# A change to a kernel

A Trainium2 kernel in raw Bass. Each change is traced through the code before it is run; then its result is given, and at the end why.

## The inputs

From the reference program:

~~~python
D_MODEL = 1024
BATCH = 1
SEQ = 512
DEPTH = 2
N_MIXERS = 2
HEAD_DIM_A = 64
DIL_GROUPS = ((128, 1), (512, 4), (2048, 16))
HEADS_PER_GROUP_A = 6
N_HEADS_A = HEADS_PER_GROUP_A * len(DIL_GROUPS)
WIDTH_A = N_HEADS_A * HEAD_DIM_A
N_BUCKETS = 32
T5_MAX_DISTANCE = 1024
N_HEADS_B = 16
QK_NOPE_DIM = 64
QK_ROPE_DIM = 32
V_HEAD_DIM = 64
Q_LORA_RANK = 256
KV_LORA_RANK = 128
WIDTH_B = N_HEADS_B * V_HEAD_DIM
IN_B = Q_LORA_RANK + KV_LORA_RANK + QK_ROPE_DIM + WIDTH_B
ROPE_THETA = 10000.0
Q_BLOCK = 128
DEPTH_A = (DEPTH + N_MIXERS - 1) // N_MIXERS
DEPTH_B = DEPTH // N_MIXERS
DEEPNORM_ALPHA = (2.0 * DEPTH) ** 0.25
DEEPNORM_BETA = (8.0 * DEPTH) ** -0.25
LN_EPS = 1e-5
RMS_EPS = 1e-6
NEG_INF = -1e30
N_META = 16
D_RNN = D_MODEL
LRU_HEADS = 16
LRU_HEAD_DIM = D_RNN // LRU_HEADS
CONV_A = 4
LRU_C = 8.0
D_CONV = D_MODEL
CONV_B = 3
N_GROUPS = 4
EXPERTS_PER_GROUP = 8
N_EXPERTS = N_GROUPS * EXPERTS_PER_GROUP
TOP_K = 2
D_EXPERT = D_MODEL // 2
BLK = 128
def setup_inputs(seed=0):
    out = dict(first_inputs(seed))
    for name, value in second_inputs(seed + 1).items():
        if name != "x":
            out[name + "_2"] = value
    return out
def setup_inputs(seed=0):
    import zlib
    import numpy as np
    out = dict(_drawn_inputs(seed))
    spreads = {}
    factors = {'c': 2.848,
     'rel_bias': 8.0,
     'ada_b': 8.0,
     'a_w_in': 4.845,
     'a_w_out': 6.33,
     'b_w_in': 2.958,
     'b_q_norm': 8.0,
     'b_w_uq': 8.0,
     'b_kv_norm': 8.0,
     'b_w_out': 2.967,
     'lru_conv_b_2': 3.353,
     'lru_b_a_2': 41.419,
     'lru_b_i_2': 21.352,
     'moe_b_group_2': 5.532,
     'moe_b_expert_2': 17.858}
    for name, (base, spread) in spreads.items():
        noise = np.random.default_rng([zlib.crc32(name.encode()), seed]).standard_normal(out[name].shape)
        drawn = base * np.exp(spread * noise) if base else spread * noise
        out[name] = __import__('jax').numpy.asarray(drawn.astype(out[name].dtype))
    for name, factor in factors.items():
        out[name] = (out[name] * factor).astype(out[name].dtype)
    return out
~~~

## The kernel

This version passes the check below. Parts that the changes do not touch are left out, as marked.

~~~python
from contextlib import ExitStack
import numpy as np
import concourse.bass as bass
from concourse import mybir
F32 = mybir.dt.float32
BF16 = mybir.dt.bfloat16
I32 = mybir.dt.int32
U32 = mybir.dt.uint32
ALU = mybir.AluOpType
ACT = mybir.ActivationFunctionType
AX = mybir.AxisListType
P = 128
D = 1024
DC = D // P
S = 512
NT = S // P
META = 16
TM = META + S
# ... lines 19 to 33 left out
NE = 32
NG = 4
EPG = NE // NG
FE = 512
FC = FE // P
CAP = 64
# ... lines 40 to 45 stand in the diff
ALPHA = 4.0 ** 0.25
LN_EPS = 1e-5
RMS_EPS = 1e-6
# ... lines 49 to 57 left out
def constants():
# ... lines 59 to 75 left out
    rot = np.stack([np.concatenate([cos, cos]), np.concatenate([-sin, sin])], axis=1).astype(np.float32)
# ... lines 77 to 79 left out
def expert_stream(l):
    out = [("expert", l, (e, w)) for e in range(FIXED) for w in range(2)] + [("expert", l, (e, 2)) for e in range(FIXED)]
    for e in range(FIXED, NE):
        out += [("expert", l, (e, w)) for w in range(2)] + [("expert", l, (e - 1, 2))] * (e > FIXED)
# ... lines 84 to 102 left out
TURN = {k: n for n, k in enumerate(STREAM)}
def place_slabs():
    slot, use, prev, last, ring_at = [], [], [], {}, 0
    for n, (kind, l, _) in enumerate(STREAM):
        if kind == "expert":
            i = n - TURN[("expert", l, (0, 0))]
            cycle = [(ring_at + j) % RING for j in range(RING)] + list(range(RING, SLABS))
# ... lines 110 to 118 left out
assert 3 * NE % SLABS == 0
# ... lines 120 to 127 left out
HEAVY_AT = tuple(range(FIXED, FIXED + 4 * HEAVY, 4))
def expert_ranks():
    light = iter(range(HEAVY, NE - FIXED))
    return [NE - FIXED + s if s < FIXED else HEAVY_AT.index(s) if s in HEAVY_AT else next(light) for s in range(NE)]
RANK = expert_ranks()
# ... lines 133 to 138 stand in the diff
    j = []
    for i, t in enumerate(order):
        j += [f"{out}_{t}"] + ([f"router{l}_{order[i - 2]}"] if i > 1 else [])
    return j + [f"router{l}_{t}" for t in order[-2:]] + [f"ranks{l}", f"table{l}"]
# ... lines 143 to 169 left out
for _i, (_l, _s) in enumerate(LATE_MODS):
    FILL_A.setdefault(MOD_AT[_i], []).append(f"mod{_l}_{_s}")
# ... lines 172 to 178 left out
assert len(JOB) == len(JOBS)
UNITS_A = [(0, 2 * c + i, n) for c in range(GC) for n in range(NT) for i in range(2)] + \
# ... lines 181 to 187 left out
def build(nc, a, out):
    with ExitStack() as ctx:
        def sb(name, shape, dt=F32):
            return ctx.enter_context(nc.sbuf_tensor(name, shape, dt))
        def sem(name):
            return ctx.enter_context(nc.semaphore(name))
        ring = sb("ring", [P, RING * SLAB])
        arena = sb("arena", [P, 24576])
        lnp = sb("lnp", [P, 2, D])
        gate_b = sb("gate_b", [P, D])
        ident = sb("ident", [P, P])
        ones = sb("ones", [P, P])
        before = sb("before", [P, P], BF16)
# ... lines 201 to 207 left out
        expert_of = arena[:, 24528:24560]
        group_of = sb("group_of", [P, NE])
        negm = sb("negm", [P, GROUPS, NT, HPG])
        den = sb("den", [P, GROUPS, NT, HPG])
        nmax = sb("nmax", [P, 8])
# ... lines 213 to 218 stand in the diff
        over_i = sb("over_i", [1, NOVER + 1], I32)
        gates = sb("gates", [P, 2, 5])
        ps = ctx.enter_context(nc.psum_tensor("ps", [P, 8, 512], F32))
        def at(o, n):
            return arena[:, o:o + n]
        X = at(0, 5 * D).rearrange("p (t d) -> p t d", d=D)
        HT = at(5120, DC * TM).rearrange("p (c t) -> p c t", t=TM)
        R0 = 9344
# ... lines 227 to 231 left out
        pt_a = [at(4608, 512), at(R0 + 14592, 512), lnp[:, 1, 0:512], lnp[:, 1, 512:D]]
        x_first = at(qkv_at[1], NT * D).rearrange("p (t d) -> p t d", d=D)
# ... lines 234 to 239 left out
        rows_t = at(R0 + 12288, S)
        rows_s = at(R0 + 12800, S)
        vB = at(0, NT * D).rearrange("p (t f) -> p t f", f=D)
# ... lines 243 to 259 left out
        tB = at(R0 + 13732, TM)
        xcs = [at(R0 + 8192 + TM * i, TM) for i in range(2)]
        NC_ = S + 2
# ... lines 263 to 272 stand in the diff
        rw = at(R0 + 12288, 2 * DC * 36).rearrange("p (l c n) -> p l c n", l=2, c=DC)
        rb = at(R0 + 12864, 72).rearrange("p (l n) -> p l n", l=2)
        lg = at(R0 + 12936, 5 * 40).rearrange("p (t n) -> p t n", n=40)
# ... lines 276 to 289 left out
        need_i = at(23936 + NE * 6, NE).bitcast(I32)
        rank_i = at(24160, 5 * NE).bitcast(I32).rearrange("p (t n) -> p t n", n=NE)
        row_of = at(R0, 10).rearrange("p (t k) -> p t k", k=2)
# ... lines 293 to 299 stand in the diff
        ovt = at(R0 + 6656, NOVER * NE)[0:1].rearrange("p (j e) -> p j e", e=NE)
        column_no = at(R0 + 14976, P)
        block_no = at(R0 + 15104, NBLK)
        assign_no = at(R0 + 15160, 10)
        part_no = at(R0 + 15170, 1)
        ovf = at(RT + 1250, NOVER + 1)
# ... lines 306 to 315 left out
        x1_d = dram("x1_rows", [S, D])
        h_d = [dram(f"h_rows{l}", [(TM, S)[l], D]) for l in range(2)]
        ya_d = [dram(f"assignment_rows{l}", [2 * (TM, S)[l], D]) for l in range(2)]
# ... lines 319 to 323 left out
        consts_in, numbers_set, hot_ready = sem("consts_in"), sem("numbers_set"), sem("hot_ready")
# ... lines 325 to 344 left out
        fac_in, fac_exp = sem("fac_in"), sem("fac_exp")
        s_ready, root_ready = sem("s_ready"), sem("root_ready")
        lam_a, lam_b = sem("lam_a"), sem("lam_b")
# ... lines 348 to 354 stand in the diff
        zg_ready, gate_done = sem("zg_ready"), sem("gate_done")
        yo_sent = [sem(f"yo_sent{i}") for i in range(2)]
        yin_in = [sem(f"yin_in{t}") for t in range(5)]
        alpha_done, scale_ready = sem("alpha_done"), sem("scale_ready")
        comb_done = sem("comb_done")
        ov = [{n: sem(f"over_{n}{l}") for n in ("w", "x", "xt", "xc", "g", "t", "z", "hs", "tg", "h", "y", "yo", "out")}
# ... lines 361 to 367 left out
        def tokens(tile):
            return slice(0, META) if tile == 4 else slice(META + P * tile, META + P * (tile + 1))
# ... lines 370 to 376 left out
        def taken(eng, name):
            eng.wait_ge(proj_free[JOB[name] % 2], JOB[name] // 2 + 1)
# ... lines 379 to 384 stand in the diff
            eng.wait_ge(proj_done, JOB[name] + 1)
        def backwards(ap):
            dims = [list(x) for x in ap.ap]
            step, n = dims[-1]
            return bass.AP(ap.tensor, ap.offset + step * (n - 1), dims[:-1] + [[-step, n]])
        def spread(ap, at_dim, n):
            dims = [list(x) for x in ap.ap]
            return bass.AP(ap.tensor, ap.offset, dims[:at_dim] + [[0, n]] + dims[at_dim:])
# ... lines 393 to 405 left out
        def consumed(turn):
            kind, l, s = STREAM[turn]
            if kind == "expert":
                at_, w = s
                return (gate_done, gu_ready, y_ready)[w], NBS * l + BLOCKS_TO[at_]
            last = {
                "ada": lambda: f"mod{l}_{s}",
                "win_a": lambda: f"qkv{s[1]}_{(2, 5, 9)[s[0]]}" if s[0] < 3 else f"sgA_{3 * s[1] + 2}",
# ... lines 414 to 417 left out
                "lru_in": lambda: f"{'ux' if s > 1 else 'uy'}_{3 + 4 * (s % 2)}",
                "lru_out": lambda: "outC_3",
                "sc_in": lambda: f"{('bg', 'cg', 'cv')[s[0]]}_{3 + 4 * s[1]}",
# ... lines 421 to 423 left out
        def source(kind, l, s):
# ... lines 425 to 434 left out
            if kind == "win_b":
                lo = (0, 416, 928)[s]
                return cols_(a["b_w_in"][0], lo, (416, 512, 512)[s])
# ... lines 438 to 447 left out
            if kind == "sc_in":
                return cols_(a["sc_w_in_2"][0], D * s[0] + 512 * s[1], 512)
            return rows_(a["sc_w_out_2"][0], 512 * s, 512)
        def expert_source(l, e, w):
            t = a[("moe_w_gate_2", "moe_w_up_2", "moe_w_down_2")[w]][l]
            t = t[bass.ds(e, 1)] if not isinstance(e, int) else t[e:e + 1]
# ... lines 454 to 458 left out
        def expert_slab(turn, w):
            return shaped(turn, DC, FE) if w < 2 else shaped(turn, 2, 2 * D)
# ... lines 461 to 463 left out
        def _(sp):
# ... lines 465 to 469 left out
            def experts(l):
                chosen, first = {}, TURN[("expert", l, (0, 0))]
                for _, _, (at_, w) in expert_stream(l):
                    turn = TURN[("expert", l, (at_, w))]
                    if (at_, w) == (FIXED, 0):
                        sp.wait_ge(order_ready, l + 1)
                    if at_ < FIXED:
                        chosen[at_] = at_
                    elif w == 0:
                        chosen[at_] = sp.value_load(order_i[RANK[at_]:RANK[at_] + 1, 0:1], min_val=0, max_val=NE - 1)
                    if PREV[turn] is not None:
                        sp.wait_ge(*consumed(PREV[turn]))
                    if turn == first + RING:
                        done(sp, f"router{l}_3")
                    if turn == first + RING + 1:
                        sp.wait_ge(*((yT_ready, DC) if l == 0 else (comb_done, COMBINED[(3, 3)] + 1)))
                    sp.dma_start(expert_slab(turn, w), expert_source(l, chosen[at_], w)).then_inc(slab_landed[SLOT[turn]], 16)
                o, base = ov[l], TURN[("expert", l, (0, 0))]
                sp.wait_ge(y_ready, NBS * (l + 1))
                sp.wait_ge(route_ready, l + 1)
                n_over = sp.value_load(over_i[0:1, NOVER:NOVER + 1], min_val=0, max_val=NOVER)
                with sp.If(n_over > 0):
                    for j in range(NOVER):
                        with sp.If(n_over > j):
# ... lines 494 to 496 left out
                            for w in range(3):
                                sp.dma_start(expert_slab(base + w, w), expert_source(l, e, w)).then_inc(o["w"], 16)
# ... lines 499 to 516 left out
        def _(pe):
# ... lines 518 to 561 left out
            def router(l):
                def tile(t):
# ... lines 564 to 567 left out
                    b0, _ = begin(f"router{l}_{t}")
# ... lines 569 to 571 left out
            SPLIT = META + 3 * P
# ... lines 573 to 585 left out
            def feature_major(name, w, cols_, moving, m=P):
                lo = SPLIT if name in started else 0
# ... lines 588 to 605 left out
            def modulation(l, s):
                acc = slab(TURN[("ada", l, s)])[:, 0:512]
                pe.wait_ge(mod_sum, 6 * l + s + 1)
                b0, _ = begin(f"mod{l}_{s}")
# ... lines 610 to 619 left out
            b0, _ = begin("params")
            end(pe.transpose(b0[:, 0:NROWS], prow[0:NROWS, :], ident[0:NROWS, 0:NROWS]))
            b0, _ = begin("taps")
# ... lines 623 to 626 left out
            for g in range(3):
                b0, _ = begin(f"toep{g}")
# ... lines 629 to 634 left out
            def qkv(g, i):
# ... lines 636 to 644 left out
                else:
                    n = i - 6
                    b0, _ = begin(f"qkv{g}_{i}")
# ... lines 648 to 654 left out
            def rows_job(name):
                g = int(name[-1])
                pe.wait_ge(probs_ready, (24, 30, 36)[g])
                b0, _ = begin(name)
# ... lines 659 to 661 left out
            def scores_a(u):
# ... lines 663 to 669 left out
                lo, c = 64 * (h % 2), h // 2
# ... lines 671 to 679 left out
            def width_a(u):
                g, _, n = UNITS_A[u]
# ... lines 682 to 733 left out
            for c in range(9):
                b0, _ = begin(f"fac_{c}")
# ... lines 736 to 752 left out
            b0, _ = begin("rms0")
            end(product(b0, [(ones[:], sgB[:, 0, :]), (ones[:], sgB[:, 1, :])]))
            b0, _ = begin("rms1")
# ... lines 756 to 775 left out
            def qn_kn(h):
                b0, _ = begin(f"qn_{h}")
                end(product(b0[0:QW, :], [(wq[:, k, QW * h:QW * (h + 1)], latB[:, k, :]) for k in range(2)]))
                b0, _ = begin(f"kn_{h}")
# ... lines 780 to 784 left out
            def scores_b(u):
# ... lines 786 to 795 left out
                b = ps[:, 4 + U % 2, :]
                pe.matmul(b, qB[h % 4][0:QW, P * t:P * (t + 1)], kB[h % 4][0:QW, :], start=True, stop=True)\
                  .then_inc(scores_ready, 1)
            def pv_b(u):
# ... lines 800 to 805 left out
                o = ps[:, (7, 3)[pair % 2], P * t:P * (t + 1)]
# ... lines 807 to 828 left out
            parts_b = [(shaped(turns[k // 4], 4, D), k % 4) for k in range(DC)]
# ... lines 830 to 833 left out
            out_and_turn(2, 1, range(NT), lambda t: token_major(f"outB_{t}", t, lambda k: oT_b[:, k, P * t:P * (t + 1)],
                                                                [(shaped(turns[k // 4], 4, D), k % 4) for k in range(DC)]),
                         early=[(f"{n}_0", t, shaped(t, DC, 512), slice(0, P), BOTH)
                                for n, t in (("uy", TURN[("lru_in", 0, 0)]), ("ux", TURN[("lru_in", 0, 2)]))])
            ht_wait(pe, 2)
            def lru_gates(c):
                pe.wait_ge(bd_in[c % 2], 16 * 4 * (c // 2 + 1))
                pe.wait_ge(xc_ready, c + 1)
                for i, name in enumerate(("ra", "ri")):
                    b0, b1 = begin(f"{name}_{c}")
# ... lines 844 to 846 left out
            for c in range(DC):
                for s, name in ((c // 4, "uy"), (2 + c // 4, "ux")):
                    turn = TURN[("lru_in", 0, s)]
                    landed(pe, turn)
                    feature_major(f"{name}_{c}", shaped(turn, DC, 512), slice(P * (c % 4), P * (c % 4 + 1)), BOTH)
# ... lines 852 to 858 left out
            parts_c = [(shaped(turns[k // 4], 4, D), k % 4) for k in range(DC)]
# ... lines 860 to 862 left out
            out_and_turn(3, 2, (4, 0, 1, 2, 3), lambda t: token_major(f"outC_{t}", t, lambda k: yT[:, k, tokens(t)],
                                                                      [(shaped(turns[k // 4], 4, D), k % 4) for k in range(DC)]),
                         router(0), hold=True)
            def route(l):
                tiles = range(5 if l == 0 else 4)
                pe.wait_ge(onehot_ready, l + 1)
                b0, _ = begin(f"ranks{l}")
# ... lines 870 to 872 left out
                b0, _ = begin(f"table{l}")
                n = 2 * len(tiles)
                for i in range(n):
                    r = rows_of(i // 2)
# ... lines 877 to 885 stand in the diff
                    for i in range(2):
                        ins = pe.matmul(ps[CAP * i:CAP * (i + 1), bank_, 256 * j:256 * (j + 1)], rows_t[:, k, :],
                                        w[:, k, 256 * i:256 * (i + 1)], start=k == 0, stop=k == DC - 1)
                return ins
            def turn_hidden(src, bank_):
                for c in range(2):
                    ins = pe.transpose(ps[:, bank_, P * c:P * (c + 1)], src[:, c:256:2], ident[:])
                return ins
            def down(w, hidden, bank_):
                for k in range(FC):
                    for i in range(2):
                        o = D * (k % 2) + 512 * i
# ... lines 898 to 918 stand in the diff
                    pe.wait_ge(hb_ready, B - 1)
                pe.wait_ge(hs_ready, B + 1)
                turn_hidden(hs[B % 2], 4 + B % 2).then_inc(tg_ready, 1)
            def block_out(l, n):
                B = NBS * l + n
                td = TURN[("expert", l, (BLOCKS[n][0], 2))]
# ... lines 925 to 928 left out
                down(expert_slab(td, 2), hb[B % 2], 6 + B % 2).then_inc(y_ready, 1)
            def over_blocks(l):
                o, base = ov[l], TURN[("expert", l, (0, 0))]
                pe.wait_ge(route_ready, l + 1)
                n_over = pe.value_load(over_i[0:1, NOVER:NOVER + 1], min_val=0, max_val=NOVER)
                with pe.If(n_over > 0):
# ... lines 935 to 945 stand in the diff
                            down(expert_slab(base + 2, 2), hb[0], 6).then_inc(o["y"], 1)
                            pe.wait_ge(o["yo"], j + 1)
                        with pe.Else():
                            pe.nop()
                with pe.Else():
                    pe.nop()
# ... lines 952 to 966 stand in the diff
            route(0)
            experts(0)
# ... lines 969 to 971 left out
            start_early([(f"{n}_0", t, shaped(t, DC, 512), slice(0, P), HALVES)
# ... lines 973 to 975 left out
            for c in range(DC):
                for t, name in ((1, "cg"), (2, "cv"), (0, "bg")):
                    turn = TURN[("sc_in", 0, (t, c // 4))]
                    landed(pe, turn)
                    feature_major(f"{name}_{c}", shaped(turn, DC, 512), slice(P * (c % 4), P * (c % 4 + 1)),
# ... lines 981 to 986 left out
            out_and_turn(5, 4, range(NT), lambda t: token_major(f"outD_{t}", t, lambda k: zT[:, k, P * t:P * (t + 1)],
                                                                [(shaped(turns[k // 4], 4, D), k % 4) for k in range(DC)]),
# ... lines 989 to 991 left out
            assert count[0] == len(JOBS)
        GELU_C = float(np.sqrt(2.0 / np.pi))
        ztmp = at(R0 + 13056, D)
# ... lines 995 to 1000 left out
        def SENT(l, par):
            return 16 * ((NBS * (l + 1) + 1 - par) // 2)
        def halves(ap2):
            return ap2.rearrange("p (a b) -> p a b", a=2)
        def job_bank(name, n=512):
            return ps[:, bank(name), 0:n]
        def job_pair(name, n=512):
            return ps[:, bank(name):bank(name) + 2, 0:n]
# ... lines 1009 to 1015 left out
        def _(act):
# ... lines 1017 to 1036 left out
            def turn_copy(k, t):
# ... lines 1038 to 1041 left out
                if k >= 2:
                    ins = act.activation(HT[:, 0:4, tokens(t)], src[:, 0:4 * r].rearrange("p (c t) -> p c t", t=r), ACT.Copy)
# ... lines 1044 to 1087 left out
            def pt_copy(U, pT):
# ... lines 1089 to 1092 left out
                act.activation(pT[U % 4][:, 0:w], ps[:, (6, 1)[U % 2], 0:w], ACT.Copy).then_inc(pt_copied, 1)
            for i in range(10):
                qkv_out(0, i)
            for u in range(NUA + 1):
                if u < NUA:
# ... lines 1098 to 1104 left out
                    else:
                        for n in range(NT):
                            t = slice(P * n, P * (n + 1))
# ... lines 1108 to 1130 left out
            for i in range(4):
                act.activation(kB[i][NOPE:QW, :], krB[0:ROPE, :], ACT.Copy).then_inc(kr_ready, 1)
# ... lines 1133 to 1138 left out
            for t in range(NT):
                done(act, f"vB_{t}")
                free(act.activation(halves(vB[:, t, :]), job_pair(f"vB_{t}"), ACT.Copy), f"vB_{t}")
            def qn_kn_out(h):
                for name, dst, n in ((f"qn_{h}", qB[h % 4], QW), (f"kn_{h}", kB[h % 4], NOPE)):
# ... lines 1144 to 1146 left out
                    free(act.activation(dst[0:n, :], job_bank(name)[0:n, :], ACT.Copy), name)
# ... lines 1148 to 1151 left out
            for u in range(NUB + 2):
                if u < NUB:
# ... lines 1154 to 1156 left out
                    act.activation(scores_sb[U % 3], ps[:, 4 + U % 2, :], ACT.Exp, bias=nmax[:, 4 + U % 4:5 + U % 4],
# ... lines 1158 to 1177 left out
            for c in range(DC):
# ... lines 1179 to 1186 left out
                    act.wait_ge(xc_ready, c)
                free(act.activation(halves(upad[:, 3:TM + 3]), job_pair(f"ux_{c}", 264), ACT.Copy), f"ux_{c}")
                if c:
# ... lines 1190 to 1200 stand in the diff
                    act.wait_ge(hs_ready, B - 1)
                act.activation(zg[B % 2], ps[:, 2 + B % 2, 0:256], ACT.Tanh, scale=0.5).then_inc(tanh_ready, 1)
            def yo_copy(B):
                act.wait_ge(y_ready, B + 1)
                if B >= 2:
# ... lines 1206 to 1219 stand in the diff
                n_over = act.value_load(over_i[0:1, NOVER:NOVER + 1], min_val=0, max_val=NOVER)
                with act.If(n_over > 0):
# ... lines 1222 to 1228 stand in the diff
                            if j == 0:
                                act.wait_ge(yo_sent[0], SENT(l, 0))
                            else:
                                act.wait_ge(o["out"], 16 * j)
                            act.activation(yo[0], ps[:, 6, :], ACT.Copy).then_inc(o["yo"], 1)
# ... lines 1234 to 1244 left out
            for c in range(DC):
# ... lines 1246 to 1248 left out
                free(act.activation(halves(cgs[c % 2]), job_pair(f"cg_{c}", 257), ACT.Copy), f"cg_{c}")
# ... lines 1250 to 1255 left out
        def _(vec):
# ... lines 1257 to 1295 left out
            def modulation(l, s):
                name = f"mod{l}_{s}"
# ... lines 1298 to 1329 left out
            def logits(l):
                def tile(t):
                    r, name = rows_of(t), f"router{l}_{t}"
# ... lines 1333 to 1580 left out
            for c in range(DC):
# ... lines 1582 to 1589 left out
                xc = xcs[c % 2]
                step(vec.tensor_scalar(xc, upad[:, 0:TM], col("conv_w", c), col("conv_b", c), ALU.mult, ALU.add))
                for k in range(1, 4):
                    ins = vec.scalar_tensor_tensor(xc, upad[:, k:TM + k], col("conv_w", 8 * k + c), xc, ALU.mult, ALU.add)
# ... lines 1594 to 1602 left out
            def route(l):
# ... lines 1604 to 1653 left out
                mark(vec.tensor_scalar(need_i, load, float(CAP - 1), None, ALU.add))
# ... lines 1655 to 1657 left out
                mark(vec.tensor_scalar(need_i, need_i, 6, None, ALU.arith_shift_right))
                mark(vec.tensor_scalar(ci, ci, 6, None, ALU.arith_shift_right))
                settle()
                mark(vec.tensor_reduce(rank, compared, AX.X, ALU.add))
# ... lines 1662 to 1668 stand in the diff
                free(vec.scalar_tensor_tensor(A, T_, float(-CAP), c, ALU.mult, ALU.add), name)
                taken(vec, name)
                settle()
                mark(vec.tensor_reduce(cnt[0:NE, 0, 0:1], key[0:NE], AX.X, ALU.add))
                mark(vec.tensor_tensor(need, need, heavy, ALU.subtract))
                mark(vec.scalar_tensor_tensor(over_at, heavy, float(1 - NBS), base_of, ALU.add, ALU.add))
# ... lines 1675 to 1692 left out
                for i in range(2 * nt):
                    t, k = i // 2, i % 2
                    mark(vec.tensor_scalar(row_hot[:, i, :], column_no, row_of[:, t, k:k + 1], None, ALU.is_equal))
                    vec.tensor_scalar(block_hot[:, i, :], block_no, block_of[:, t, k:k + 1], assign_no[:, i:i + 1],
                                      ALU.is_equal, ALU.mult).then_inc(hot_ready, 1)
                name = f"table{l}"
                done(vec, name)
                step(vec.tensor_scalar(emptied, job_bank(name, NBLK), 0.0, float(EMPTY), ALU.is_equal, ALU.mult))
                free(vec.scalar_tensor_tensor(emptied, job_bank(name, NBLK), -1.0, emptied, ALU.add, ALU.add), name)
# ... lines 1702 to 1709 stand in the diff
                step(vec.tensor_scalar(ovf[0:1, 0:NOVER], ovf[0:1, 0:NOVER], float(NE - 1), None, ALU.min))
                vec.tensor_copy(over_i[0:1, :], ovf[0:1, :]).then_inc(route_ready, 1)
            def turned_hidden(bank_):
                return ps[:, bank_, 0:256].rearrange("p (c h t) -> p h c t", c=2, h=2)
            def hidden(B):
                vec.wait_ge(tanh_ready, B + 1)
                z, b = zg[B % 2], 2 + B % 2
                vec.scalar_tensor_tensor(z, z, 1.0, ps[:, b, 0:256], ALU.add, ALU.mult).then_inc(zg_ready, 1)
# ... lines 1718 to 1720 left out
                vec.scalar_tensor_tensor(hs[B % 2], z, 0.5, ps[:, b, 256:512], ALU.mult, ALU.mult).then_inc(hs_ready, 1)
# ... lines 1722 to 1726 left out
            def experts(l):
                for n in range(NBS):
                    if n == 2:
                        alpha(l)
                    hidden(NBS * l + n)
                    hidden_copy(NBS * l + n)
                o = ov[l]
                n_over = vec.value_load(over_i[0:1, NOVER:NOVER + 1], min_val=0, max_val=NOVER)
                vec.wait_ge(y_ready, NBS * (l + 1))
                with vec.If(n_over > 0):
                    for j in range(NOVER):
                        with vec.If(n_over > j):
                            vec.wait_ge(o["t"], j + 1)
                            vec.scalar_tensor_tensor(zg[0], zg[0], 1.0, ps[:, 2, 0:256], ALU.add, ALU.mult).then_inc(o["z"], 1)
                            vec.wait_ge(o["z"], j + 1)
                            vec.scalar_tensor_tensor(hs[0], zg[0], 0.5, ps[:, 2, 256:512], ALU.mult, ALU.mult).then_inc(o["hs"], 1)
                            vec.wait_ge(o["tg"], j + 1)
# ... lines 1744 to 1787 left out
        def _(pool):
# ... lines 1789 to 1794 left out
            mark(pool.memset(ident[:], 0.0))
# ... lines 1796 to 1798 left out
            pool.affine_select(out=ident[:], in_=ident[:], compare_op=ALU.not_equal, fill=1.0, base=0,
                               pattern=[[-1, P]], channel_multiplier=1).then_inc(pool_set, 1)
            pool.memset(ones_h[:], 1.0).then_inc(pool_set, 1)
            pool.affine_select(out=before[:], in_=before[:], compare_op=ALU.is_gt, fill=0.0, base=0,
                               pattern=[[1, P]], channel_multiplier=-1).then_inc(pool_set, 1)
# ... lines 1804 to 1806 left out
            mark(pool.iota(expert_of[:], pattern=[[1, NE]], base=0, channel_multiplier=0, allow_small_or_imprecise_dtypes=True))
            mark(pool.iota(key_bias[:], pattern=[[-1, NE]], base=NE - 1, channel_multiplier=0, allow_small_or_imprecise_dtypes=True))
            mark(pool.memset(upper[:], 0.0))
            settle()
            for e in range(FIXED):
                mark(pool.memset(key_bias[:, e:e + 1], -1e6 * (e + 1)))
                settle()
            mark(pool.memset(upper[CAP:P, :], 1.0))
            settle()
            mark(pool.iota(group_of[:], pattern=[[1, NG], [0, EPG]], base=0, channel_multiplier=0, allow_small_or_imprecise_dtypes=True))
# ... lines 1817 to 1821 left out
            pool.dma_start(bias0, bass.AP(bvec.tensor, 0, [[1, P], [1536, HPG], [1, 384]])).then_inc(toep_in, 16)
            for g in (1, 2):
                pool.dma_start(bias12[g - 1], bass.AP(bvec.tensor, 512 * g + P, [[1, P], [1536, HPG], [1, P]])).then_inc(toep_in, 16)
            LNP = [(a["ln_g"][0], a["ln_b"][0]), (a["ln_g"][1], a["ln_b"][1])] + [
                (a["ln_g_2"][l, i], a["ln_b_2"][l, i]) for l in range(2) for i in range(2)]
            def load_lnp(l):
                for i in range(2):
                    v = LNP[l][i]
                    pool.dma_start(lnp[:, i, :], bass.AP(v.tensor, v.offset, [[0, P], [1, D]])).then_inc(lnp_in, 16)
# ... lines 1831 to 1865 left out
            def load_bd(c):
                if c >= 2:
                    done(pool, f"ri_{c - 2}")
                for i, w in enumerate((a["lru_w_a_2"], a["lru_w_i_2"])):
                    for h in range(2):
                        s = slice(64 * h, 64 * h + 64)
# ... lines 1872 to 1879 left out
            load_lnp(2)
            for c in range(2, DC):
                load_bd(c)
# ... lines 1883 to 1890 stand in the diff
                .then_inc(numbers_set, 1)
            for l in range(2):
                pool.dma_start(rw[:, l, :, 0:NG], a["moe_w_group_2"][l].rearrange("(c p) n -> p c n", p=P)).then_inc(rw_in, 16)
                pool.dma_start(rw[:, l, :, NG:36], a["moe_w_expert_2"][l].rearrange("(c p) n -> p c n", p=P)).then_inc(rw_in, 16)
                vg, ve = a["moe_b_group_2"][l], a["moe_b_expert_2"][l]
                pool.dma_start(rb[:, l, 0:NG], bass.AP(vg.tensor, vg.offset, [[0, P], [1, NG]])).then_inc(rw_in, 16)
                pool.dma_start(rb[:, l, NG:36], bass.AP(ve.tensor, ve.offset, [[0, P], [1, NE]])).then_inc(rw_in, 16)
# ... lines 1898 to 1929 stand in the diff
                pool.wait_ge(route_ready, l + 1)
                n_over = pool.value_load(over_i[0:1, NOVER:NOVER + 1], min_val=0, max_val=NOVER)
# ... lines 1932 to 1938 stand in the diff
                        with pool.Else():
                            pool.nop()
                with pool.Else():
# ... lines 1942 to 1973 left out
def kernel(**inputs):
# ... lines 1975 to 1986 left out
    out = nc.dram_tensor("out_0_dram", (1, S, D), F32, kind="ExternalOutput").ap()
# ... lines 1988 to 1990 left out
~~~

## The check

Each version is built for the chip and then run in the instruction-level simulator with its race detector on. The run must end, and the outputs must be finite and agree with the reference within bounds. A version can fail by a data race, a semaphore race, a deadlock, NaN or inf, wrong values, a read of memory that it has not written, or a refusal by the build. The simulator fills memory that was never written with NaN and refuses most reads of bytes that still belong to an earlier tile.

## Change 1, to the kernel above

~~~diff
--- before.py
+++ after.py
@@ -40,6 +40,7 @@
 HEAVY = 7
 FIXED = 2
 NBS = NE + HEAVY
+NPR = (NBS + 1) // 2
 NOVER = 16
 NBLK = NBS + NOVER
 EMPTY = 1 << 20
@@ -133,6 +134,8 @@
 def expert_blocks():
     return [(s, RANK[s] + min(RANK[s], HEAVY) + i) for s in range(NE) for i in range(1 + (RANK[s] < HEAVY))]
 BLOCKS = expert_blocks()
+assert [c for _, c in BLOCKS] == [NBS - FIXED + i for i in range(FIXED)] + [c for g in range(HEAVY) for c in (
+    2 * g, 2 * g + 1, *range(2 * HEAVY + 3 * g, 2 * HEAVY + 3 * g + 3))] + list(range(5 * HEAVY, NBS - FIXED))
 BLOCKS_TO = [sum(s <= t for s, _ in BLOCKS) for t in range(NE)]
 assert len(BLOCKS) == NBS and sorted(c for _, c in BLOCKS) == list(range(NBS))
 def with_router(out, l, order):
@@ -213,6 +216,7 @@
         dsum = sb("dsum", [P, 8])
         slot_tok = arena[:, 23760:23760 + NBLK].bitcast(I32)
         half_id = arena[:, 23824:23824 + NBLK].bitcast(I32)
+        pair_tok = arena[:, 23880:23880 + NPR].bitcast(I32)
         key_bias = sb("key_bias", [P, NE])
         upper = sb("upper", [P, 1])
         order_i = mod[0:NE].rearrange("p l n -> p (l n)")[:, 0:1].bitcast(I32)
@@ -263,10 +267,10 @@
         zT = at(R0, DC * S).rearrange("p (c t) -> p c t", t=S)
         zpad = [at(R0 + 4224 + 528 * i, NC_) for i in range(2)]
         cgs = [at(R0 + 5280 + 528 * i, NC_) for i in range(2)]
-        xe = [at(R0 + D * i, D) for i in range(4)]
-        xeT = [at(R0 + 4096 + 512 * i, 512).rearrange("p (c t) -> p c t", t=CAP) for i in range(2)]
-        zg = [at(R0 + 5120 + 256 * i, 256) for i in range(2)]
-        hs = [at(R0 + 5632 + 256 * i, 256) for i in range(2)]
+        xe = [at(R0 + D * i, D) for i in range(3)]
+        xeT = [at(R0 + 4096 + 1024 * i, 1024).rearrange("p (c t) -> p c t", t=P) for i in range(2)]
+        zg = [at(R0 + 3072 + 256 * i, 256) for i in range(2)]
+        hs = [at(R0 + 3584 + 256 * i, 256) for i in range(2)]
         hb = [at(R0 + 6144 + 256 * i, 256).rearrange("p (c h t) -> p h c t", c=2, h=2) for i in range(2)]
         yo = [at(R0 + 7168 + 512 * i, 512) for i in range(2)]
         yin = [at(R0 + 2 * D * i, 2 * D).rearrange("p (k d) -> p k d", k=2) for i in range(5)]
@@ -293,7 +297,7 @@
         block_of = at(R0 + 16, 10).rearrange("p (t k) -> p t k", k=2)
         picked = at(R0 + 32, 2 * 5 * NE).rearrange("p (k t n) -> p k t n", k=2, n=NE)
         blk = at(R0 + 352, 5 * NE).rearrange("p (t n) -> p t n", n=NE)
-        emptied = at(R0 + 512, NBLK)
+        emptied = at(R0 + 3072, NBLK)
         row_hot = at(R0 + 576, 10 * P).rearrange("p (i r) -> p i r", r=P)
         compared = at(R0 + 576, NE * NE).rearrange("p (a b) -> p a b", b=NE)
         block_hot = at(R0 + 1856, 10 * NBLK).rearrange("p (i b) -> p i b", b=NBLK)
@@ -348,7 +352,7 @@
         rw_in, h_out = sem("rw_in"), sem("h_out")
         pg_in, pg_exp, onehot_ready, tok_ready = (sem(n) for n in ("pg_in", "pg_exp", "onehot_ready", "tok_ready"))
         order_ready = sem("order_ready")
-        xe_landed = [sem(f"xe_landed{i}") for i in range(4)]
+        xe_landed = [sem(f"xe_landed{i}") for i in range(3)]
         xt_done, xet_copied = sem("xt_done"), sem("xet_copied")
         gu_ready, tanh_ready, hs_ready, tg_ready, hb_ready, y_ready, yo_ready = (
             sem(n) for n in ("gu_ready", "tanh_ready", "hs_ready", "tg_ready", "hb_ready", "y_ready", "yo_ready"))
@@ -379,6 +383,10 @@
         def ht_wait(eng, k):
             for h in range(2):
                 eng.wait_ge(turn_copied[h], TURNED[(k, 3)] + 1)
+        def pair_rows(j):
+            return P if 2 * j + 1 < NBS else CAP
+        def turned_pair(n):
+            return ps[:, 0:2, :].rearrange("p b (c t) -> p (b c) t", t=P)[:, :, 0:n]
         def turn_bank(n, h):
             return ps[:, 4 + 2 * (n % 2) + h, :]
         def done(eng, name):
@@ -877,9 +885,10 @@
                     pe.wait_ge(hot_ready, (0, 10)[l] + i + 1)
                     ins = pe.matmul(b0[:, 0:NBLK], row_hot[0:r, i, :], block_hot[0:r, i, :], start=i == 0, stop=i == n - 1)
                 end(ins)
-            def turn_rows(rows, bank_):
+            def turn_rows(rows, n):
                 for c in range(DC):
-                    ins = pe.transpose(ps[:, bank_, CAP * c:CAP * (c + 1)], rows[0:CAP, c:D:DC], ident[0:CAP, 0:CAP])
+                    o = P * (c % 4)
+                    ins = pe.transpose(ps[:, c // 4, o:o + n], rows[0:n, c:D:DC], ident[0:n, 0:n])
                 return ins
             def wide(w, j, rows_t, bank_):
                 for k in range(DC):
@@ -898,21 +907,24 @@
                         ins = pe.matmul(ps[CAP * i:CAP * (i + 1), bank_, :], hidden[:, k // 2, k % 2, :], w[:, k // 2, o:o + 512],
                                         start=k == 0, stop=k == FC - 1)
                 return ins
-            def turn_slots(B):
-                pe.wait_ge(xe_landed[B % 4], 16 * (B // 4 + 1))
-                if B >= 2:
-                    pe.wait_ge(xet_copied, B - 1)
-                turn_rows(xe[B % 4], B % 2).then_inc(xt_done, 1)
+            def turn_pair(l, j):
+                J = NPR * l + j
+                pe.wait_ge(xe_landed[J % 3], 16 * (J // 3 + 1))
+                if J:
+                    pe.wait_ge(xet_copied, J)
+                turn_rows(xe[J % 3], pair_rows(j)).then_inc(xt_done, 1)
             def block_in(l, n):
                 B = NBS * l + n
                 tg, tu = (TURN[("expert", l, (BLOCKS[n][0], w))] for w in range(2))
-                pe.wait_ge(xet_copied, B + 1)
+                J = NPR * l + n // 2
+                rows_t = xeT[J % 2][:, :, CAP * (n % 2):CAP * (n % 2 + 1)]
+                pe.wait_ge(xet_copied, J + 1)
                 if B >= 2:
                     pe.wait_ge(hs_ready, B - 1)
                 landed(pe, tg)
-                wide(expert_slab(tg, 0), 0, xeT[B % 2], 2 + B % 2).then_inc(gate_done, 1)
+                wide(expert_slab(tg, 0), 0, rows_t, 2 + B % 2).then_inc(gate_done, 1)
                 landed(pe, tu)
-                wide(expert_slab(tu, 1), 1, xeT[B % 2], 2 + B % 2).then_inc(gu_ready, 1)
+                wide(expert_slab(tu, 1), 1, rows_t, 2 + B % 2).then_inc(gu_ready, 1)
             def block_turn(l, n):
                 B = NBS * l + n
                 if B >= 2:
@@ -935,11 +947,11 @@
                     for j in range(NOVER):
                         with pe.If(n_over > j):
                             pe.wait_ge(o["x"], 16 * (j + 1))
-                            turn_rows(xe[0], 0).then_inc(o["xt"], 1)
+                            turn_rows(xe[0], CAP).then_inc(o["xt"], 1)
                             pe.wait_ge(o["xc"], j + 1)
                             pe.wait_ge(o["w"], 48 * (j + 1))
-                            wide(expert_slab(base, 0), 0, xeT[0], 2)
-                            wide(expert_slab(base + 1, 1), 1, xeT[0], 2).then_inc(o["g"], 1)
+                            wide(expert_slab(base, 0), 0, xeT[0][:, :, 0:CAP], 2)
+                            wide(expert_slab(base + 1, 1), 1, xeT[0][:, :, 0:CAP], 2).then_inc(o["g"], 1)
                             pe.wait_ge(o["hs"], j + 1)
                             turn_hidden(hs[0], 4).then_inc(o["tg"], 1)
                             pe.wait_ge(o["h"], j + 1)
@@ -952,15 +964,15 @@
             def experts(l):
                 pe.wait_ge(proj_free[0], (count[0] + 1) // 2)
                 pe.wait_ge(proj_free[1], count[0] // 2)
-                turn_slots(NBS * l)
-                turn_slots(NBS * l + 1)
+                turn_pair(l, 0)
+                turn_pair(l, 1)
                 for n in range(NBS):
                     block_in(l, n)
                     if n:
                         block_out(l, n - 1)
                     block_turn(l, n)
-                    if n + 2 < NBS:
-                        turn_slots(NBS * l + n + 2)
+                    if n % 2 and n + 3 < NBS:
+                        turn_pair(l, (n + 3) // 2)
                 block_out(l, NBS - 1)
                 pe.wait_ge(yo_ready, NBS * (l + 1))
                 over_blocks(l)
@@ -1190,11 +1202,12 @@
                     lru_decay(c - 1)
             lru_decay(7)
             normed_and_turned(3, 2, (4, 0, 1, 2, 3))
-            def xet_copy(B):
-                act.wait_ge(xt_done, B + 1)
-                if B >= 2:
-                    act.wait_ge(gu_ready, B - 1)
-                act.activation(xeT[B % 2], ps[:, B % 2, :].rearrange("p (c t) -> p c t", t=CAP), ACT.Copy).then_inc(xet_copied, 1)
+            def xet_copy(l, j):
+                J, n = NPR * l + j, pair_rows(j)
+                act.wait_ge(xt_done, J + 1)
+                if J >= 2:
+                    act.wait_ge(gu_ready, NBS * l + max(0, 2 * j - 2))
+                act.activation(xeT[J % 2][:, :, 0:n], turned_pair(n), ACT.Copy).then_inc(xet_copied, 1)
             def gate_tanh(B):
                 act.wait_ge(gu_ready, B + 1)
                 if B >= 2:
@@ -1206,14 +1219,15 @@
                     act.wait_ge(yo_sent[B % 2], 16 * (B // 2))
                 act.activation(yo[B % 2], ps[:, 6 + B % 2, :], ACT.Copy).then_inc(yo_ready, 1)
             def experts(l):
-                xet_copy(NBS * l)
-                xet_copy(NBS * l + 1)
+                xet_copy(l, 0)
+                xet_copy(l, 1)
                 for B in range(NBS * l, NBS * (l + 1)):
                     gate_tanh(B)
                     if B > NBS * l:
                         yo_copy(B - 1)
-                    if B + 2 < NBS * (l + 1):
-                        xet_copy(B + 2)
+                    n = B - NBS * l
+                    if n % 2 and n + 3 < NBS:
+                        xet_copy(l, (n + 3) // 2)
                 yo_copy(NBS * (l + 1) - 1)
                 o = ov[l]
                 act.wait_ge(route_ready, l + 1)
@@ -1222,7 +1236,7 @@
                     for j in range(NOVER):
                         with act.If(n_over > j):
                             act.wait_ge(o["xt"], j + 1)
-                            act.activation(xeT[0], ps[:, 0, :].rearrange("p (c t) -> p c t", t=CAP), ACT.Copy).then_inc(o["xc"], 1)
+                            act.activation(xeT[0][:, :, 0:CAP], turned_pair(CAP), ACT.Copy).then_inc(o["xc"], 1)
                             act.wait_ge(o["g"], j + 1)
                             act.activation(zg[0], ps[:, 2, 0:256], ACT.Tanh, scale=0.5).then_inc(o["t"], 1)
                             act.wait_ge(o["y"], j + 1)
@@ -1662,7 +1676,7 @@
                 mark(vec.tensor_copy(T_, ci))
                 mark(vec.tensor_copy(need, need_i))
                 settle()
-                vec.wait_ge(numbers_set, 4)
+                vec.wait_ge(numbers_set, 8)
                 mark(vec.scalar_tensor_tensor(key[0:NE], rank[0:NE], part_no[0:NE], expert_of[0:NE], ALU.is_equal, ALU.mult))
                 mark(vec.tensor_scalar(heavy, rank, float(HEAVY), None, ALU.is_lt))
                 mark(vec.scalar_tensor_tensor(base_of, rank, float(HEAVY), rank, ALU.min, ALU.add))
@@ -1702,8 +1716,11 @@
                 taken(vec, name)
                 mark(vec.tensor_copy(slot_tok, emptied))
                 settle()
-                vec.tensor_scalar(slot_tok, slot_tok, 1, None, ALU.arith_shift_right).then_inc(tok_ready, 1)
+                lo, hi = slice(0, CAP), slice(CAP, P)
+                vec.tensor_scalar(pair_tok[lo], slot_tok[lo, 0:NBS:2], 1, None, ALU.arith_shift_right).then_inc(tok_ready, 1)
+                vec.tensor_scalar(pair_tok[hi, 0:NBS // 2], slot_tok[hi, 1:NBS:2], 1, None, ALU.arith_shift_right).then_inc(tok_ready, 1)
                 vec.tensor_scalar(half_id, emptied, 2.0, upper[:, 0:1], ALU.mult, ALU.add).then_inc(tok_ready, 1)
+                vec.tensor_scalar(slot_tok[lo, NBS:NBLK], slot_tok[lo, NBS:NBLK], 1, None, ALU.arith_shift_right).then_inc(tok_ready, 1)
                 step(vec.tensor_tensor(ovt, spread(cnt[0:1, 2, :], 1, NOVER), spread(expert_of[0:1, 0:NOVER], 2, NE), ALU.is_le))
                 mark(vec.tensor_copy(ovf[0:1, NOVER:NOVER + 1], cnt[0:1, 2, NE - 1:NE]))
                 step(vec.tensor_reduce(ovf[0:1, 0:NOVER], ovt, AX.X, ALU.add))
@@ -1883,8 +1900,15 @@
             pool.wait_ge(yT_ready, DC)
             pool.iota(column_no, pattern=[[0, 2], [1, CAP]], base=0, channel_multiplier=0, allow_small_or_imprecise_dtypes=True)\
                 .then_inc(numbers_set, 1)
-            pool.iota(block_no, pattern=[[1, NBLK]], base=0, channel_multiplier=0, allow_small_or_imprecise_dtypes=True)\
-                .then_inc(numbers_set, 1)
+            fives = block_no[:, FIXED:FIXED + 5 * HEAVY].rearrange("p (g j) -> p g j", j=5)
+            lights = NE - FIXED - HEAVY
+            for at_, pattern, first in ((block_no[:, 0:FIXED], [[1, FIXED]], NBS - FIXED),
+                                        (fives[:, :, 0:2], [[2, HEAVY], [1, 2]], 0),
+                                        (fives[:, :, 2:5], [[3, HEAVY], [1, 3]], 2 * HEAVY),
+                                        (block_no[:, FIXED + 5 * HEAVY:NBS], [[1, lights - 3 * HEAVY]], 5 * HEAVY),
+                                        (block_no[:, NBS:NBLK], [[1, NOVER]], NBS)):
+                pool.iota(at_, pattern=pattern, base=first, channel_multiplier=0, allow_small_or_imprecise_dtypes=True)\
+                    .then_inc(numbers_set, 1)
             pool.iota(assign_no, pattern=[[2 * P, 5], [1, 2]], base=1, channel_multiplier=2, allow_small_or_imprecise_dtypes=True)\
                 .then_inc(numbers_set, 1)
             pool.iota(part_no, pattern=[[0, 1]], base=0, channel_multiplier=1, allow_small_or_imprecise_dtypes=True)\
@@ -1898,32 +1922,35 @@
             def rows_out(l, t):
                 r0 = P * t
                 pool.dma_start(h_d[l][r0:r0 + rows_of(t), :], X[0:rows_of(t), t, :]).then_inc(h_out, 16)
-            def gather_rows(l, column, to):
-                return pool.indirect_dma_start(out=to[0:CAP], out_offset=None, in_=h_d[l],
-                                               in_offset=bass.IndirectOffsetOnAxis(ap=slot_tok[0:CAP, column:column + 1], axis=0),
+            def gather_rows(l, rows, to):
+                return pool.indirect_dma_start(out=to, out_offset=None, in_=h_d[l],
+                                               in_offset=bass.IndirectOffsetOnAxis(ap=rows, axis=0),
                                                bounds_check=(TM if l == 0 else S) - 1, oob_is_err=False)
             def scatter_rows(l, column, of):
                 return pool.indirect_dma_start(out=ya_half[l],
                                                out_offset=bass.IndirectOffsetOnAxis(ap=half_id[:, column:column + 1], axis=0),
                                                in_=of, in_offset=None, bounds_check=4 * (TM if l == 0 else S) - 1, oob_is_err=False)
-            def gather(l, n):
-                B = NBS * l + n
-                if B >= 4:
-                    pool.wait_ge(xt_done, B - 3)
-                gather_rows(l, BLOCKS[n][1], xe[B % 4]).then_inc(xe_landed[B % 4], 16)
+            def gather(l, j):
+                J, n = NPR * l + j, pair_rows(j)
+                if J >= 3:
+                    pool.wait_ge(xt_done, J - 2)
+                gather_rows(l, pair_tok[0:n, j:j + 1], xe[J % 3][0:n]).then_inc(xe_landed[J % 3], 16)
             def scatter(l, n):
                 B = NBS * l + n
                 pool.wait_ge(yo_ready, B + 1)
-                scatter_rows(l, BLOCKS[n][1], yo[B % 2]).then_inc(yo_sent[B % 2], 16)
+                scatter_rows(l, n, yo[B % 2]).then_inc(yo_sent[B % 2], 16)
             def experts(l):
-                pool.wait_ge(tok_ready, 2 * l + 2)
+                pool.wait_ge(tok_ready, 4 * l + 2)
                 pool.wait_ge(h_out, 16 * (5 if l == 0 else 9))
-                for n in range(4):
-                    gather(l, n)
+                for j in range(3):
+                    gather(l, j)
+                pool.wait_ge(tok_ready, 4 * l + 4)
+                gather(l, 3)
+                gather(l, 4)
                 for n in range(NBS):
                     scatter(l, n)
-                    if n + 4 < NBS:
-                        gather(l, n + 4)
+                    if n % 2 and (n + 9) // 2 < NPR:
+                        gather(l, (n + 9) // 2)
                 for par in range(2):
                     pool.wait_ge(yo_sent[par], SENT(l, par))
                 o = ov[l]
@@ -1932,7 +1959,7 @@
                 with pool.If(n_over > 0):
                     for j in range(NOVER):
                         with pool.If(n_over > j):
-                            gather_rows(l, NBS + j, xe[0]).then_inc(o["x"], 16)
+                            gather_rows(l, slot_tok[0:CAP, NBS + j:NBS + j + 1], xe[0][0:CAP]).then_inc(o["x"], 16)
                             pool.wait_ge(o["yo"], j + 1)
                             scatter_rows(l, NBS + j, yo[0]).then_inc(o["out"], 16)
                             pool.wait_ge(o["out"], 16 * (j + 1))
~~~

### Trace

1. The hunks in order.
- Constants: NPR = (39+1)//2 = 20.
- An assert fixes the order of `BLOCKS`.
- `pair_tok` is new at arena 23880..23900.
- `xe` goes from 4 tiles to 3, `xeT` doubles, and `zg` and `hs` move to R0+3072..4096.
- `emptied` moves from R0+512 to R0+3072.
- `xe_landed` goes from 4 semaphores to 3.
- Helpers `pair_rows` and `turned_pair` are added.
- PE: `turn_rows` spans banks 0 and 1, `turn_pair` replaces `turn_slots`, and `block_in` reads half of an `xeT`.
- Overflow on PE and ACT uses 64-column slices.
- ACT: `xet_copy` works per pair.
- DVE: the `numbers_set` wait becomes 8, and four `tok_ready` increments replace two.
- Pool: `block_no` is written by five iotas, gathers go per pair, and scatter is indexed by n.

2. Does the assert hold? RANK of slots 0 and 1 is 30 and 31, giving columns 37 and 38. HEAVY_AT is 2, 6, ..., 26. Slot 2 gives 0, 1; slots 3 to 5 give 14, 15, 16; slot 6 gives 2, 3; slots 7 to 9 give 17, 18, 19. Slots 30 and 31 have ranks 28 and 29, columns 35 and 36, equal to `range(35, 37)`. It holds.

3. Does `block_no` match? Positions 0..1 are 37, 38. `fives` covers 2..36 with 2g+{0,1} and 14+3g+{0,1,2}. Positions 37..38 use count 23-21 = 2, base 35. Positions 39..54 hold 39..54. Table column n therefore belongs to block n, so `half_id` at column n is right. The increments are 1+5+1+1 = 8, matching the wait. `block_no` ends at R0+15159, below `assign_no` at R0+15160.

4. Does `pair_tok` hold the right rows? `column_no` repeats 0..63 twice, so partitions 64..127 of the table repeat the slots. `slot_tok[lo, 0:39:2]` has 20 columns, and `slot_tok[hi, 1:39:2]` has 19. Column 19 of the upper half is unwritten, but `pair_rows(19)` is 64, so the gather reads only 0:64. The overflow columns 39..54 are shifted in place, apart from the columns read for the pairs. The owners of 23880..23936 are partly in lines left out; the printed names (`half_id` to 23879, `need_i` after 23936) do not overlap it.

5. Layout: `xe` R0..3072, `zg` 3072..3584, `hs` 3584..4096, `xeT` 4096..6144, `hb` 6144..6656, `ovt` 6656..7168, `yo` 7168..8192. These are disjoint among themselves. `emptied` occupies R0+3072..3127, inside `zg[0]`; this is followed in step 10. Skipped gather rows leave older bytes in partitions 64..127 of `xe`. Whether every one of those was written rests partly on the address of `yT`, which is left out; `row_hot` and other full-height tiles cover part of them.

6. PSUM: eight transposes at 128*(c%4) in bank c//4 fill banks 0 and 1, each within one bank. `turned_pair(n)` merges b stride 512 with four c of stride 128, a legal view, and ACT may read several banks (the Trainium skill, Advanced Engine Details, allows it). PE waits `xet_copied, J` before each new pair, so both banks have been read. Before pair 0 it waits on both `proj_free`. No bank conflict here.

7. `xeT` reuse: pair j overwrites pair j-2, whose last block is 2j-3, and the wait is `gu_ready` ≥ 39l+2j-2. j=2: 2, blocks 0 and 1 done. j=19, l=0: 36, blocks 34 and 35 done. l=1, j=0: J=20, wait 39, all done; j=1 also 39, covering block 38. Closed.

8. PE trips: pairs 0 and 1 first; n=1 turns pair 2, n=3 pair 3, n=35 pair 19, n=37 none. ACT follows the same test. Pool: gathers 0..4, then n=1 gives 5, n=29 gives 19, n=31 gives 20 and stops. `gather(4)` waits `xt_done` 2, met by PE's opening pairs. `gather(5)` waits 3, which PE reaches at the end of n=1, while `scatter(1)` needs `yo_copy(1)`, later still on ACT. Pair 19 at n=35 needs only scatter 29 before it. There is no cycle. Landing counts: J=3 on semaphore 0 waits 32 and J=20 on semaphore 2 waits 112, its seventh gather. They agree.

9. Is `tok_ready` ≥ 4l+2 ambiguous? All increments come from DVE, and the Trainium skill (PSUM page) calls the VectorE queue strict FIFO. The first two are the pair tables. Full counts are 4 and 8, and both waits match. Gathers 0..2 write R0..3072; DVE reads nothing there after increment 2, since `emptied` has moved. Closed for the gathers.

10. What else can write `emptied` early? DVE's third increment is `vec.tensor_scalar(half_id, emptied, 2.0, upper[:, 0:1], ...)`, which reads R0+3072..3127 on 128 partitions. ACT writes `zg[B % 2]`; for B=0 this is R0+3072..3328, all partitions. Before the change the gathers waited for both increments, the `half_id` one included, and everything downstream inherited that order.

11. The chain to the B=0 write: `gate_tanh(0)` waits `gu_ready` 1 and skips the `hs_ready` wait because B < 2. `gu_ready` 1 comes from `block_in(0, 0)`, which waits `xet_copied` 1 and the two slabs, again with no `hs_ready` wait. PE passed `turn_pair` 0 and 1, needing `xe_landed[0]` and `xe_landed[1]` at 16. Gathers 0 and 1 are issued after `tok_ready` 2 only; the wait for 4 comes after gather 2. ACT's `xet_copy` 0 and 1 wait only on PE. `proj_free` is incremented by the DVE `free` of the table job, before `half_id`.

12. Could the slabs carry the order? Block 0 uses turns first and first+1. SP waits for `order_ready` only at slot FIXED, later in its queue, and those waits are for other events. `route_ready` follows `half_id`, but PE and ACT read it only after all blocks. The `hidden(0)` write of `zg[0]` is on DVE after `half_id`, which is ordered, but it is not the first writer. The architecture page of the Trainium skill states that engines run independently and only semaphores order them. The printed chain leaves the read and the tanh write unordered.

13. Layer 1: the first block is B=39, which writes `zg[1]` at R0+3328, clear of `emptied`. B=40 writes `zg[0]`, but PE's `block_turn` of block 39 waits `hs_ready` 40, which DVE gives after `half_id`. That layer is ordered, so the fault is confined to l=0, B=0.

14. Weighing: arithmetic, pairing, counts and bank reuse all close. The one fault is the write-after-read on `emptied` by ACT's first tanh. In time it is separated by a gather, transposes and sixteen matmuls, so values would almost surely be right. A detector that asks for a semaphore path would report it, while one that looks only at overlap in time would not. The forecast is a data race, with a real chance of passing.

Verdict before the run: it fails with a data race (chance of passing: 38 in 100).

### Result

The version failed with a data race.

~~~text
RaceCondition: Single-core race (core 0)
WRITE(arena) without proper synchronization with prior op READ(arena) which is DVE instruction #931, but this WRITE is only synchronized with DVE instructions through #930.
Prior Instruction I-16114 : DVE TensorScalarPtr out=[dt.int32@arena_set+23824:[[24576, 128], [1, 55]]] in=[dt.float32@arena_set+12416:[[24576, 128], [1, 55]], 2, dt.float32@upper_set:[[1, 128], [1, 1]]] op0=AluOpType.mult reverse0=False op1=AluOpType.add reverse1=False apply_transpose=False is_tensor_scalar_addr=False is_scalar_tensor_tensor=False is_tensor_tensor_scan=False negate_second_output=False  update:S[tok_ready]++1
Current Instruction I-13199 : ACT Activation wait:S[gu_ready]>=1 out=[dt.float32@arena_set+12416:[[24576, 128], [1, 256]]] in=[dt.float32@ps_set+1024:[[4096, 128], [1, 256]], 0, 0.5, 0] func=ActivationFunctionType.Tanh  update:S[tanh_ready]++1
~~~

## Trying a fix

Steps 10 to 12 found this. The READ is DVE #931, the `half_id` instruction reading 55 words of `emptied` at 12416, which is R0+3072. The WRITE is the Tanh into `zg[0]` behind `gu_ready` 1. ACT needs a path from `tok_ready` 3; waiting there keeps gathers 0 to 2 early.

~~~diff
--- before.py
+++ after.py
@@ -1222,4 +1222,5 @@
                 xet_copy(l, 0)
                 xet_copy(l, 1)
+                act.wait_ge(tok_ready, 4 * l + 4)
                 for B in range(NBS * l, NBS * (l + 1)):
                     gate_tanh(B)
~~~

ACT now writes `zg[0]` only after all four `tok_ready` increments of the layer, so the read in #931 precedes it. DVE gives them without needing any expert tanh, hence no cycle; counts 4 and 8 match the Pool waits, and later increments come after the counted ones in the DVE queue. Both opening pair copies stay ahead of the wait. The remaining risk is a second fault hidden so far, likely in left-out lines: `pair_tok` space or the skipped rows of `xe`. Chance of passing: 82 in 100.

The patched version passed the check.

The run confirms that ordering ACT's tanh after the `half_id` read removes the race, and the check found no second fault; the patched version was not run on a chip. One clause of the try is too wide: DVE gives layer 1's `tok_ready` increments after its layer 0 `hidden` calls, which need layer 0's tanhs. ACT issues those tanhs before its layer 1 wait, so there is still no cycle. The patch cures the fault. It orders more than needed: count 3 in layer 0 would do, as step 13 shows layer 1 ordered already. ACT gives up overlap with the later increments, while gathers 0 to 2 stay early. Waiting in Pool before gather 0 would cost that.

## Why change 1 failed

The message gives the rule: a write must be synchronized, through semaphores, with the last reads of the same bytes on another engine. In the passing kernel the gathers waited for `2 * l + 2`, both increments, so the `half_id` read was covered.

On a chip the hazard is real, since nothing orders the engines, but the gap in time is long; wrong row ids would be unlikely (not run).

The trace in hindsight. The forecast before the first run was right, and steps 10 to 12 decided it. One count is false. Step 14: "sixteen matmuls" before the tanh; `gu_ready` 1 follows both `wide` calls, 2 × 16 = 32 matmuls. Step 14's doubt whether the detector asks for a semaphore path is settled: it does. The patched version keeps the pairing, counts, PSUM reuse and stale gather rows of steps 2 to 9, so the simulator accepts them, including step 5's doubt that rested on the left-out address of `yT`.

To carry over. When a wait is lowered to let gathers start earlier, list every read and write it used to cover. Follow each such buffer, at its new address if it moved, to the conflicting accesses on other engines, and check that the semaphore chain of each passes through the completion of the covered access.
